# A change to a kernel

A Trainium2 kernel in raw Bass. Each change is traced through the code before it is run; then its result is given, and at the end why.

## The inputs

From the reference program:

~~~python
D_MODEL = 1024
BATCH = 1
SEQ = 512
DEPTH = 2
HEAD_DIM = 64
ROT_DIM = HEAD_DIM // 4
ROPE_THETA = 500000.0
A_GROUPS = ((128, 1), (512, 4), (2048, 16))
A_HEADS = 8
B_HEADS = D_MODEL // (2 * HEAD_DIM)
D_FF = ((8 * D_MODEL // 3 + 255) // 256) * 256
CONV_WIDTH = 3
Q_BLOCK = 128
N_A_LAYERS = DEPTH // 2
N_B_LAYERS = DEPTH - N_A_LAYERS
NORM_EPS = 1e-6
SUBLN_EPS = 1e-5
NEG_INF = -1e30
kernel_name = "yoco_dilated_diffattn_convffn_block"
~~~

The reference program's inputs, by name, type and shape:

~~~text
x: float32 [1, 512, 1024]
c: float32 [1, 1024]
positions: int32 [1, 512]
mod_mix_w: float32 [2, 1024, 3072]
mod_mix_b: float32 [2, 3072]
mod_ffn_w: float32 [2, 1024, 3072]
mod_ffn_b: float32 [2, 3072]
norm_pre_mix: float32 [2, 1024]
norm_post_mix: float32 [2, 1024]
norm_pre_ffn: float32 [2, 1024]
norm_post_ffn: float32 [2, 1024]
ffn_w_gate: float32 [2, 1024, 2816]
ffn_w_up: float32 [2, 1024, 2816]
ffn_conv_w: float32 [2, 3, 2816]
ffn_conv_b: float32 [2, 2816]
ffn_w_down: float32 [2, 2816, 1024]
a_w_qkv: float32 [1, 1024, 4608]
a_w_o: float32 [1, 512, 1024]
kv_norm: float32 [1024]
kv_mod_w: float32 [1024, 2048]
kv_mod_b: float32 [2048]
b_w_k: float32 [1024, 1024]
b_w_v: float32 [1024, 1024]
b_w_q: float32 [1, 1024, 1024]
b_lambda_q1: float32 [1, 64]
b_lambda_k1: float32 [1, 64]
b_lambda_q2: float32 [1, 64]
b_lambda_k2: float32 [1, 64]
b_subln: float32 [1, 128]
b_w_o: float32 [1, 1024, 1024]
~~~

## The kernel

This version passes the check below. Parts that the changes do not touch are left out, as marked.

~~~python
import math
from contextlib import ExitStack
import numpy as np
import concourse.bass as bass
from concourse import mybir
F32 = mybir.dt.float32
F32R = mybir.dt.float32r
BF16 = mybir.dt.bfloat16
I32 = mybir.dt.int32
ALU = mybir.AluOpType
ACT = mybir.ActivationFunctionType
AX = mybir.AxisListType
P = 128
# ... lines 14 to 22 left out
CLASSES = 4
# ... lines 24 to 27 left out
        self.stream, self.k, self.step, self.before = stream, k, step, before
# ... lines 29 to 39 left out
    def done(self, sig, ahead=0):
        return self._number(sig, ahead, 1)
    def here(self, sig, ahead=0):
        event = self.n.get(sig.stream, 0) + ahead
        return sig.sems[event % sig.k], sig.step
    def at(self, stream, k):
        assert self.turn is None or self.per.get(stream, 0) % k == 0, (stream, k)
        return self.n.get(stream, 0) % k
    def passed(self, stream, events=1):
        self.n[stream] = self.n.get(stream, 0) + events
# ... lines 50 to 71 left out
def yoco_trunk(nc, x, c, positions, mod_mix_w, mod_mix_b, mod_ffn_w, mod_ffn_b,
# ... lines 73 to 76 left out
    _, T, D = x.shape
    FF = ffn_w_gate.shape[2]
    DT = D // P
    FT = FF // P
    NT = T // P
    A_INNER = a_w_o.shape[1]
    PAIRS = A_INNER // P
# ... lines 84 to 88 left out
    WARM, WARM_START = 24, 8
    assert (T, D, NT) == (512, 1024, CLASSES) and FT == 22 and PAIRS == 4 and HEADS_B == 8
    MIX, FFN, KV = (0, 3 * DT), (6 * DT, 9 * DT), 12 * DT
    NMOD = 14 * DT
    C_ROW, PRE_MIX, POST_MIX, PRE_FFN, POST_FFN, KVN = 0, DT, 3 * DT, 5 * DT, 7 * DT, 9 * DT
    NVEC = 10 * DT
    CONV = 4 * FT
    with ExitStack() as ctx:
# ... lines 97 to 99 left out
        raw = sb("raw", [P, 3, 1024])
        whi = sb("whi", [P, 3, 1024], F32R)
        wlo = sb("wlo", [P, 3, 1024], F32R)
        mraw = sb("mraw", [P, 2, DT // 2, 2 * P])
        macc = sb("macc", [P, DT, P])
        identf = sb("identf", [P, P])
# ... lines 106 to 123 left out
        tmp = sb("tmp", [P, 4, T])
# ... lines 125 to 134 left out
        with ffn_mem:
            hhi = sb("hhi", [P, DT, T], F32R, ffn_mem)
            hlo = sb("hlo", [P, DT, T], F32R, ffn_mem)
            ghi = sb("ghi", [P, FT, T], F32R, ffn_mem)
            glo = sb("glo", [P, FT, T], F32R, ffn_mem)
        with l0_mem:
            sb("h_area0", [P, 2 * DT, T], F32, l0_mem)
            qhi, qlo, khi0, klo0 = (sb(name, [P, 3, T], F32R, l0_mem) for name in ("qhi", "qlo", "khi0", "klo0"))
            vA = sb("vA", [P, 3, NT, A_INNER], F32, l0_mem)
# ... lines 144 to 146 left out
            oA = sb("oA", [P, PAIRS, NT, P], F32, l0_mem)
            masks = sb("masks", [P, (6 * CLASSES + 2) * P], BF16, l0_mem)
        with ExitStack() as o_mem:
            ohi = sb("ohi", [P, PAIRS, T], F32R, o_mem)
            olo = sb("olo", [P, PAIRS, T], F32R, o_mem)
# ... lines 152 to 185 left out
        buffers_a = token_buffers("a", 8 * 1024)
# ... lines 187 to 193 left out
        ps = pb("ps", [P, 8, T])
# ... lines 195 to 211 left out
        def signal(name, stream, k=1, step=1, before=0):
            return Signal(nc, ctx, name, stream, k, step, before)
        w_landed = signal("w_landed", "chunk", 3, 16)
        hi_ready = signal("hi_ready", "chunk")
        lo_ready = signal("lo_ready", "chunk")
        chunk_used = signal("chunk_used", "chunk")
        acc_free = signal("acc_free", "bank", 3)
        t_ready = signal("t_ready", "tjob")
        t_free = signal("t_free", "tjob", 2)
# ... lines 221 to 223 left out
        maxed = signal("maxed", "unit")
# ... lines 225 to 230 left out
        o_rms = signal("o_rms", "unit1")
        o_normed = signal("o_normed", "unit1")
        roped = signal("roped", "rope")
# ... lines 234 to 239 stand in the diff
        qk_heads = signal("qk_heads", "gsplit")
        qk_rests = signal("qk_rests", "gsplit")
        o_turned = signal("o_turned", "ojob")
        o_split = signal("o_split", "ojob")
# ... lines 244 to 248 left out
        y_done = signal("y_done", "ydone")
# ... lines 250 to 254 left out
        u_ready = signal("u_ready", "tok")
# ... lines 256 to 267 left out
        s_chain = signal("s_chain", "schain")
# ... lines 269 to 293 left out
        m_known = signal("m_known", "m_known")
        m0_summed = signal("m0_summed", "m0_summed")
        stored = signal("stored", "stored", 1, 16)
# ... lines 297 to 302 stand in the diff
            return slice(j * P, (j + 1) * P)
        def by_class(ap):
            return ap.rearrange("p (i c) -> p c i", c=CLASSES)
        def classed(ap):
            return ap.rearrange("p (c i) -> p c i", c=CLASSES)
# ... lines 308 to 311 left out
        def _(sp):
            at = Count(sp)
            def load(src, cols=P):
                sp.wait_ge(*at.done(lo_ready, -3))
                k = src.shape[1]
                dst = raw[:, at.at("chunk", 3), 0:k * cols].rearrange("p (k n) -> p k n", n=cols)
                sp.dma_start(dst, src).then_inc(*at.here(w_landed))
                at.passed("chunk")
            def load_rows(w, kt):
                for k in range(kt):
                    sp.wait_ge(*at.done(lo_ready, -3))
                    sp.dma_start(raw[:, at.at("chunk", 3), :], w[k * P:(k + 1) * P, :]).then_inc(*at.here(w_landed))
                    at.passed("chunk")
            def columns(w, start, cols=P):
                return w[:, bass.ds(start, cols)].rearrange("(k p) n -> p k n", p=P)
            sp.dma_start(rows[C_ROW:C_ROW + DT, 0, :], c[0].rearrange("(r n) -> r n", n=P)).then_inc(*at.here(vec_landed))
            for dst, src in ((PRE_MIX, norm_pre_mix), (POST_MIX, norm_post_mix), (PRE_FFN, norm_pre_ffn), (POST_FFN, norm_post_ffn)):
                sp.dma_start(rows[dst:dst + 2 * DT, 0, :], src.rearrange("l (r n) -> (l r) n", n=P)).then_inc(*at.here(vec_landed))
            sp.dma_start(rows[KVN:KVN + DT, 0, :], kv_norm.rearrange("(r n) -> r n", n=P)).then_inc(*at.here(vec_landed))
# ... lines 331 to 340 stand in the diff
                    sp.dma_start(mstart[:, j], mod_mix_w[0][k0:k0 + D // 2, col:col + 4 * P].rearrange("(k p) n -> p k n", p=P)).then_inc(mods_landed[j].sems[0], 16)
                for n in (2 * half, 2 * half + 1):
                    load_values(0, n)
            def load_pair(pair):
                for g, w in KINDS:
                    load(columns(a_w_qkv[0][:, (g * 3 + w) * A_INNER:(g * 3 + w + 1) * A_INNER], pair * P))
            load_pair(0)
            for g in (1, 2):
                for n in range(DT // 2):
# ... lines 350 to 355 stand in the diff
                    load(columns(ffn_w_gate[layer], ft * P))
                    load(columns(ffn_w_up[layer], ft * P))
                for ft in range(FT):
# ... lines 359 to 371 left out
            for t in range(NT):
                sp.wait_ge(*at.done(x_new))
                sp.dma_start(out[0][t * P:(t + 1) * P, :], x_tok[:, t, :]).then_inc(*at.here(stored))
                at.passed("tok")
                at.passed("stored")
            sp.wait_ge(*at.done(stored, -1))
        @block.tensor
        def _(pe):
            at = Count(pe)
            def product(out_, w, rhs_hi, rhs_lo, first, last):
                slot, cols = w
# ... lines 383 to 385 left out
            def project(rhs, k0, k1, ksteps=DT, first=True, last=True, stride=P, col0=0, done=True, open_=True):
                bank = acc[at.at("bank", 3)]
                slot = at.at("chunk", 3)
                if open_:
                    if first:
                        pe.wait_ge(*at.done(acc_free, -3))
                    pe.wait_ge(*at.done(lo_ready))
                for k in range(k0, k1):
                    mm = product(bank[:], (slot, slice(k * stride + col0, k * stride + col0 + P)), rhs[0](k), rhs[1](k),
                                 first and k == 0, last and k == ksteps - 1)
                if done:
                    mm.then_inc(*at.here(chunk_used))
# ... lines 398 to 400 left out
            def keep_warm(n, bank=None):
                for _ in range(n):
                    pe.matmul((pv_acc if bank is None else bank), identb[:], causal[:], start=True, stop=True)
# ... lines 404 to 424 left out
            def spread_gain(diag):
                pe.wait_ge(*at.done(diag_ready))
                at.passed("diag")
                bank = job()
                job_done(pe.matmul(bank, onesf[:], diag, start=True, stop=True))
            def token_products(hi, lo, slot, t, k, first, last):
                for w, part in ((whi, hi), (wlo, hi), (whi, lo)):
                    for half in range(2):
                        mm = pe.matmul(ps[:, 2 * t + half, :], part[:, k, tile_cols(t)], w[:, slot, half * 512:half * 512 + 512],
                                       start=(first and w is whi and part is hi), stop=(last and part is lo))
                return mm
            def enter(sources, order):
                norms = len(set(order))
                banks, slots = [], []
# ... lines 439 to 442 left out
                def half(b, h, k0=0, k1=DT):
                    cols = slice(2 * P * h, 2 * P * h + 2 * P)
                    hi, lo = sources[b]
                    for k in range(k0, k1):
                        mm = product(banks[b][:, cols], (slots[b], slice(k * P, (k + 1) * P)), hi(k)[:, cols], lo(k)[:, cols],
                                     k == 0, k == DT - 1)
                    return mm
                for h in range(2):
                    seen = -1
                    for n, b in enumerate((0, 2, 1) if norms > 1 else (0, 1, 2)):
# ... lines 453 to 457 left out
                        last = norms > 1 and b == 2 and h == 1
                        mm = half(b, h, 0, DT - 1 if last else DT)
# ... lines 460 to 471 left out
            def turn_x(t):
                pe.wait_ge(*at.done(u_ready, t | 1))
                pe.wait_ge(*at.done(x_rms, t))
                for k in range(DT):
                    col = (k % 2) * 2 * P + (t % 2) * P
                    ins = pe.matmul(ps[:, t // 2 * 4 + k // 2, col:col + P], x_tok[:, t, tile_cols(k)], rdiag[:, t, :],
                                    start=True, stop=True)
                ins.then_inc(*at.here(x_turned, t))
            def token_stage(hi, lo, kt, diags=None, gated=False, norms=True, turn_last=None, lead=1):
# ... lines 481 to 498 left out
                for k in range(kt - 3):
                    if k >= lead:
                        operands(k)
                    for t in range(2 if k < lead else 0, NT):
                        mm = token_products(hi, lo, at.at("chunk", 3), t, k, k == 0, False)
                    mm.then_inc(*at.here(chunk_used))
                    at.passed("chunk")
                slots = [(at.n["chunk"] + b) % 3 for b in range(3)]
                for t in range(NT):
                    for b in range(3):
                        if t == 0:
                            operands(kt - 3 + b, b)
                        mm = token_products(hi, lo, slots[b], t, kt - 3 + b, kt == 3 and b == 0, b == 2)
# ... lines 512 to 515 left out
                    if t < NT - 1:
                        mm.then_inc(*at.here(y_done))
                        at.passed("ydone")
                at.passed("chunk", 3)
                if norms:
                    turn_x(1)
                    pe.wait_ge(*at.done(u_ready, 2))
# ... lines 523 to 554 left out
            def values_chunk(g, c, between=None):
                pe.wait_ge(*at.done(lo_ready))
                if g == 0:
                    pe.wait_ge(*at.done(h_ready, 2 * c + 1))
                slot = at.at("chunk", 3)
                for t in range(NT):
                    if t == 2 and between is not None:
                        between()
                    if g and c == 0:
                        pe.wait_ge(*at.done(v_out, t - NT))
# ... lines 565 to 573 stand in the diff
                mm.then_inc(*at.here(chunk_used))
                at.passed("chunk")
                if c == DT // 2 - 1:
                    at.passed("vout", NT)
            def pair_columns(first, n):
                at.passed("mod", 2 * n)
                pe.wait_ge(*at.done(m_summed, -1))
                columns_of([macc[:, 2 * ((first + j) % 4) + half, :] for j in range(n) for half in range(2)])
# ... lines 582 to 585 left out
            for k in range(DT):
                if k < 4:
                    pe.wait_ge(*at.done(t_free, -1 - k % 2))
# ... lines 589 to 602 left out
            def part(half):
                h = tiles(hhi, hlo)
                bank = ps[:, at.at("abank", 2), :]
                slot = at.at("chunk", 3)
                if half == 0:
                    pe.wait_ge(*at.done(pair_free, -2))
                    pe.wait_ge(*at.done(lo_ready))
                for k in range(half * DT // 2, (half + 1) * DT // 2):
                    mm = product(bank, (slot, slice(k * P, (k + 1) * P)), h[0](k), h[1](k), k == 0, k == DT - 1)
                if half:
                    mm.then_inc(*at.here(chunk_used))
                    at.passed("chunk")
                    at.passed("abank")
            def first_pair():
                for s in range(6):
                    if s < 2:
                        pe.wait_ge(*at.done(v_out, s - NT))
                    part(0)
                    part(1)
            def attend_pair(proj, pair):
                def group_scores(hh, g, cls, passes):
                    r = slice(hh * HEAD_DIM, (hh + 1) * HEAD_DIM)
                    for n in passes:
# ... lines 626 to 628 left out
                        mm = pe.matmul(out_, q[r, g, tile_cols(cls)], k[r, g, keys], start=(n == 0 and (g == 0 or (g, hh) == (1, 1))),
                                       stop=(n == 2), skip_group_check=True)
                    return mm
                def scores_pair(p):
                    if p:
                        pe.wait_ge(*at.done(maxed, 2 * p - 1))
                    for wide, close in ((0, 1), (1, 0)):
                        for n in range(3):
                            group_scores(wide, 0, p, (n,))
                            if wide and n == 0:
                                pe.wait_ge(*at.done(close_done, p))
                            for g in (1, 2):
                                mm = group_scores(close, g, p, (n,))
                        mm.then_inc(*at.here(ps_ready if wide else close_done, p))
                def turn_prob(p, hh):
                    pe.wait_ge(*at.done(exped, 2 * p + hh))
                    src = head_prob(p, hh, proj)
                    turn_tiles([src[:, tile_cols(e)] for e in range(4)])
                    turn_tiles([src[:, tile_cols(e)] for e in (4, 5)])
                def values(p, hh, back):
                    pe.wait_ge(*at.done(t_free, back))
                    pe.wait_ge(*at.done(t_free, back + 1))
                    pe.wait_ge(*at.done(o_out, 2 * p + hh - 1))
# ... lines 652 to 666 stand in the diff
                    scores_pair(0)
                    part(0)
                    part(1)
                    for p in range(CLASSES):
                        turn_prob(p, 0)
                        part(p % 2 if p < 3 else 1)
                        turn_prob(p, 1)
                        values(p, 0, -4)
                        if p < CLASSES - 1:
                            scores_pair(p + 1)
                            part(1 - p % 2)
                            values(p, 1, -2)
                            part(p % 2)
                    pair_columns((6, 8, 12)[pair], (2, 4, 2)[pair])
                    values(3, 1, -3)
# ... lines 682 to 707 stand in the diff
            for g in (1, 2):
                for c in range(DT // 2):
                    values_chunk(g, c)
                    if (g, c) in ((1, 2), (2, 1), (2, 3)):
                        pair_columns({(1, 2): 0, (2, 1): 2, (2, 3): 4}[g, c], 2)
# ... lines 713 to 724 stand in the diff
                for n in range(2 * FT):
                    if n > 2:
                        project(h, 0, DT)
# ... lines 728 to 739 left out
            def head_body(attend, proj, back):
                hk, hq = tiles(khi, klo), tiles(hhi, hlo)
                units = 0
                for s in range(7):
# ... lines 744 to 761 left out
                    if attend and s < 4:
                        n = s
                        L = (n + 1) * P
                        sc = scores_of(s, proj)
                        pe.wait_ge(*at.done(exped, -1 if proj or s == 0 else -2))
# ... lines 767 to 770 left out
                        for comp in range(2):
                            mm = pe.matmul(sc[:, comp, n * P:L], identb[:], causal[:, 3 * P:T], start=False, stop=True)
                        mm.then_inc(*at.here(s_ready))
# ... lines 774 to 782 left out
                    if attend and 3 <= s <= 6:
                        n = s - 3
                        pe.wait_ge(*at.done(t_free, -2 if s < 6 else -1))
                        pe.wait_ge(*at.done(o_out, n - units - 1))
                        for e in range(n + 1):
                            mm = pe.matmul(pv_acc[:, 0:P], aprobT[:, tile_cols(e)], vA1[:, e, :], start=(e == 0), stop=(e == n))
                        mm.then_inc(*at.here(pv_ready, n - units))
# ... lines 790 to 795 left out
            with at.loop(HEADS_B - 2, chunk=3, bank=3, tjob=6, unit=4, unit1=4, turnover=1):
# ... lines 797 to 800 left out
                turn_tiles([osb1[:, t, :] for t in range(NT)])
            token_stage(ohi1, olo1, HEADS_B, (tmp[:, 0, :], tmp[:, 1, :]), turn_last=turn_last_of_b, lead=2)
            ffn(4, False)
# ... lines 804 to 812 stand in the diff
                act.wait_ge(*at.done(t_ready))
                return turned[at.at("tjob", 2)]
            def job_read(ins):
                ins.then_inc(*at.here(t_free))
                at.passed("tjob")
            def spread_gain(half):
                bank = job_ready()
                job_read(act.activation(gb[:, half * T:half * T + T], bank, ACT.Copy))
            def junk(j):
                return tmp[:, 2 * j:2 * j + 2, :].rearrange("p a n -> p (a n)")
            def token_stage(kt, buffers, norms, diags=False):
# ... lines 824 to 836 left out
                def square_y(t):
                    act.wait_ge(*(at.done(chunk_used, 2 - split[0]) if t == NT - 1 else at.done(y_done, t)))
# ... lines 839 to 848 left out
                def fronts(pair, norm, ahead=0):
                    pre, shift = norm[1:]
                    act.wait_ge(*at.done(x_turned, 2 * pair + 1))
                    act.wait_ge(*at.done(n_ready, ahead - 2))
                    slot = (at.n.get("norm", 0) + ahead) % 2
# ... lines 854 to 856 left out
                    ins.then_inc(*at.here(full_front, ahead))
                def heads(pair, norm):
                    hi, slot = norm[0], at.n.get("norm", 0) % 2
# ... lines 860 to 902 left out
            act.wait_ge(*at.done(t_free))
# ... lines 904 to 914 left out
            for t in range(2):
                act.activation(xn0[:, t, :], x_tok[:, t, :], ACT.Copy, scale=X_RMS[:, t:t + 1]).then_inc(*at.here(x_scaled))
                at.passed("x_scaled")
            for k in range(DT):
# ... lines 919 to 921 left out
                act.activation(classed(z0[:, k, :]), by_class(ps[:, 4 + k % 4, :]), ACT.Copy).then_inc(*at.here(z_out, k))
            at.passed("tjob", 8)
            def h_head(k, whole):
                gain, shift = presc[:, k:k + 1], modc[:, MIX[0] + k:MIX[0] + k + 1]
                act.wait_ge(*at.done(m_known, k // 4))
                if whole:
                    act.wait_ge(*at.done(h_ready, k - 3))
                    act.activation(tmp[:, k % 3, :], z0[:, k, :], ACT.Identity, scale=gain, bias=shift)
                act.activation(hhi[:, k, :], z0[:, k, :], ACT.Identity, scale=gain, bias=shift).then_inc(*at.here(h_hi, k))
            def values_chunk(g, c):
# ... lines 932 to 938 stand in the diff
                at.passed("chunk")
                split_head()
            h_head(0, True)
            h_head(1, True)
            split_head(1)
            h_head(2, True)
            h_head(3, True)
            split_head(2)
            act.wait_ge(*at.done(angles_ready))
            for dst, j in ((sinT, 0), (cosT, 1)):
                act.activation(classed(dst[:]), by_class(ang[:, j, :]), ACT.Sin).then_inc(*at.here(sines_ready))
# ... lines 950 to 963 left out
            def read_head_of_o(dst, natural, scale=None):
                bank = job_ready()
                src = classed(bank[:]) if natural is not None else bank[:]
                func = dict(func=ACT.Copy) if scale is None else dict(func=ACT.Copy, scale=scale)
                act.activation(dst, src, **func).then_inc(*at.here(s_chain))
                at.passed("schain")
                at.passed("tjob")
            def head_of_qk(s):
                g, kind = KINDS[s]
                act.wait_ge(*at.done(roped))
                at.passed("rope")
# ... lines 975 to 984 stand in the diff
                    head_of_qk(s)
            def attend_pair(proj, pair):
                def exp(p, hh):
                    src = head_prob(p, hh, proj)
                    act.wait_ge(*at.done(maxed, 2 * p + hh))
                    act.activation(src, src, ACT.Exp, scale=-1.0, bias=nmax[:, hh, p % 2:p % 2 + 1],
                                   accum_out=den[:, p, hh:hh + 1]).then_inc(*at.here(exped, 2 * p + hh))
                def read_prob(hh):
                    for c0, c1 in ((0, 4 * P), (4 * P, 6 * P)):
                        bank = job_ready()
                        job_read(act.activation(probT[:, hh, c0:c1], bank[:, 0:c1 - c0], ACT.Copy))
                def normalised(p, hh):
                    act.wait_ge(*at.done(inv_ready, 2 * p + hh))
                    act.wait_ge(*at.done(pv_ready, 2 * p + hh))
# ... lines 999 to 1004 stand in the diff
                    chunk()
                    for p in range(CLASSES):
                        read_prob(0)
# ... lines 1008 to 1011 left out
                        read_prob(1)
                        normalised(p, 0)
                        if p < CLASSES - 1:
# ... lines 1015 to 1024 stand in the diff
                    at.passed("tjob")
# ... lines 1026 to 1050 stand in the diff
                    read_head_of_o(classed_o(ohi, PAIRS - 1), True)
            def classed_o(a, pair):
                return a[:, pair, :].rearrange("p (i c) -> p c i", c=CLASSES)
            act.preload_act_table(ACT.Exp)
            first_pair()
            for g in (1, 2):
                for c in range(DT // 2):
                    values_chunk(g, c)
# ... lines 1059 to 1065 stand in the diff
                    act.wait_ge(*at.done(chunk_used))
                    act.activation(tmp[:, 0, :], acc[at.at("bank", 3)], ACT.Identity,
                                   bias=convc[:, base + 3 * FT + ft:base + 3 * FT + ft + 1],
                                   scale=convc[:, base + 2 * FT + ft:base + 2 * FT + ft + 1]).then_inc(*at.here(tap_ready))
                    at.passed("chunk")
                    split_head()
                    act.wait_ge(*at.done(acc_free))
                    act.activation(tmp[:, 1, :], tmp[:, 0, :], ACT.Gelu_apprx_tanh).then_inc(*at.here(gelu_ready))
                    act.wait_ge(*at.done(acc_free, 1))
                    act.activation(ghi[:, ft, :], tmp[:, 2, :], ACT.Copy).then_inc(*at.here(g_hi))
# ... lines 1076 to 1084 left out
                for ft in range(FT):
                    feature_tile(ft)
                    if layer == 0 and ft in (12, 13):
                        table = (cosT, sinT)[ft - 12]
                        act.activation(by_class(tmp[:, 3, :]), classed(table[:]), ACT.Copy).then_inc(*at.here(table_natural))
                        act.wait_ge(*at.done(table_natural))
                        act.activation(table[:], tmp[:, 3, :], ACT.Copy).then_inc(*at.here(table_natural, 1))
# ... lines 1092 to 1096 left out
            def head_body(attend, proj, back, head):
                units = 0
                def read_v():
                    act.wait_ge(*at.done(chunk_used))
                    act.activation(vB1, acc[at.at("bank", 3)][:], ACT.Copy).then_inc(*at.here(acc_free))
                for s in range(7):
# ... lines 1103 to 1107 left out
                    if attend and s < 4:
                        n, u = s, s % 2
                        L = (n + 1) * P
                        act.wait_ge(*at.done(maxed))
# ... lines 1112 to 1156 left out
        def _(dve):
# ... lines 1158 to 1162 left out
            def split_rest(ahead=2):
                slot = (at.n.get("chunk", 0) + ahead) % 3
# ... lines 1165 to 1173 left out
            def gain_diagonal(set_, half, diag):
                gains = postg[:, set_ * DT + 4 * half:set_ * DT + 4 * half + 4]
                dve.tensor_tensor(diag.rearrange("p (a b) -> p a b", a=4),
                                  identf[:].rearrange("p (a b) -> p a b", a=1).to_broadcast([P, 4, P]),
                                  gains.rearrange("p (a b) -> p a b", b=1).to_broadcast([P, 4, P]),
                                  ALU.mult).then_inc(*at.here(diag_ready))
                at.passed("diag")
# ... lines 1181 to 1276 left out
            def post_gain(set_, col, gain):
                chain(dve.tensor_tensor(postg[:, set_ * DT:(set_ + 1) * DT], modc[:, col + 2 * DT:col + 3 * DT],
                                        vcol[:, gain:gain + DT], ALU.mult))
# ... lines 1280 to 1421 left out
            def mod_halves(n):
                for _ in range(n):
                    pair, half = divmod(halves_done[0], 2)
                    mod_half(macc, pair % 4, half)
                    halves_done[0] += 1
            def pair_columns(first, n):
                mod_columns(mod_column(first), 2 * n)
# ... lines 1429 to 1432 left out
            def rest_of_chunk():
                at.passed("chunk")
                split_rest()
# ... lines 1436 to 1449 left out
            def attend_pair(proj, pair):
                def maxima(p):
                    dve.wait_ge(*at.done(ps_ready, p))
                    for hh in range(2):
                        dve.tensor_tensor_reduce(head_prob(p, hh, proj), head_scores(hh), head_mask(p, hh), -1.0, 3e38,
                                                 ALU.add, ALU.min, nmax[:, hh, p % 2:p % 2 + 1]).then_inc(*at.here(maxed, 2 * p + hh))
                def inverses(p):
                    for hh in range(2):
                        dve.wait_ge(*at.done(exped, 2 * p + hh))
                        dve.reciprocal(rden[:, p, hh:hh + 1], den[:, p, hh:hh + 1]).then_inc(*at.here(inv_ready, 2 * p + hh))
                def rest_of_o(n, bank):
                    dve.wait_ge(*at.done(s_chain))
                    at.passed("schain")
                    hi, lo = (a[:, n, :].rearrange("p (i c) -> p c i", c=CLASSES) for a in (ohi, olo))
                    return dve.tensor_tensor(lo, classed(bank), hi.bitcast(F32), ALU.subtract)
                if proj:
# ... lines 1466 to 1487 left out
                    inverses(3)
# ... lines 1489 to 1492 left out
                        rest_of_qk(s)
                    rest_of_chunk()
                    at.passed("tjob", 4 * CLASSES)
# ... lines 1496 to 1514 stand in the diff
                    job_read(rest_of_o(PAIRS - 1, job_ready()))
            first_pair()
            for step in range(4, 12):
                values_chunk(step)
            pair_columns(4, 2)
            for pair in range(PAIRS):
                if pair == PAIRS - 1:
# ... lines 1522 to 1532 stand in the diff
            def ffn(layer, pairs, start, gain):
                def tap(t, ft):
                    col = layer * CONV + t * FT + ft
                    return convc[:, col:col + 1]
                def feature_tile(ft):
# ... lines 1538 to 1554 left out
                    dve.wait_ge(*at.done(chunk_used))
                    if ft:
                        dve.wait_ge(*at.done(g_ready, -1))
                    dve.tensor_tensor(tmp[:, 2, :], bank, tmp[:, 1, :], ALU.mult).then_inc(*at.here(acc_free))
# ... lines 1559 to 1564 left out
                    dve.tensor_tensor(glo[:, ft, :], tmp[:, 2, :], ghi[:, ft, :].bitcast(F32), ALU.subtract).then_inc(*at.here(g_ready))
                    at.passed("ff")
                    if ft == SPREADS[0] - 1:
                        if layer:
                            dve.wait_ge(*at.done(t_free, -1))
# ... lines 1570 to 1588 left out
            def rest_of_o(head):
                bank = job_ready()
                dve.wait_ge(*at.done(s_chain))
                at.passed("schain")
                hi, lo = (a[:, bass.ds(head, 1), :].rearrange("p a n -> p (a n)") for a in (ohi1, olo1))
                job_read(dve.scalar_tensor_tensor(lo, bank[:], small[:, SUBG:SUBG + 1], hi.bitcast(F32), ALU.mult, ALU.subtract))
            def join(n):
                L = (n + 1) * P
# ... lines 1597 to 1603 left out
            def head_body(attend, proj, back, head):
                units = 0
                for s in range(8):
                    if attend and 1 <= s <= 3:
                        join(s - 1)
                    if attend and s < 4:
                        L = (s + 1) * P
# ... lines 1611 to 1692 left out
            def token_stage(norms):
                def of_y(t):
                    pool.wait_ge(*at.done(y_summed, t))
                    rms(Y_RMS, Y_SUM, slice(t, t + 1)).then_inc(*at.here(y_rms, t))
                def of_x(t):
                    pool.wait_ge(*at.done(x_summed, t))
                    chain(rms(X_RMS, X_SUM, slice(t, t + 1)))
                    pool.tensor_scalar(rdiag[:, t, :], identf[:], X_RMS[:, t:t + 1], None, ALU.mult).then_inc(*at.here(x_rms, t))
                for t in range(NT):
                    of_y(t)
                    if norms:
                        of_x(t)
                at.passed("tok", NT)
                if norms:
                    at.passed("tokx", NT)
# ... lines 1708 to 1783 left out
~~~

## The check

Each version is built for the chip and then run in the instruction-level simulator with its race detector on. The run must end, and the outputs must be finite and agree with the reference within bounds. A version can fail by a data race, a semaphore race, a deadlock, NaN or inf, wrong values, a read of memory that it has not written, or a refusal by the build. The simulator fills memory that was never written with NaN and refuses most reads of bytes that still belong to an earlier tile.

## Change 1, to the kernel above

~~~diff
--- before.py
+++ after.py
@@ -234,6 +234,7 @@
         pair_free = signal("pair_free", "abank", 2)
         ps_ready = signal("ps_ready", "punit")
         close_done = signal("close_done", "punit")
+        v_landed = signal("v_landed", "vchunk", 2, 16)
         v_ready = signal("v_ready", "vtok")
         v_out = signal("v_out", "vout")
         inv_ready = signal("inv_ready", "unit")
@@ -297,6 +298,8 @@
         KINDS = [(g, w) for g in range(3) for w in (1, 0)]
         VECS, TABLES, ROWS = 6, 7, 6
         V_HALVES = (0, 0, 1, 1, 1, 1, 2, 2, 1, 1, 2, 0)
+        def value_cols(g):
+            return (PAIRS if g == 0 else PAIRS - 1) * P
         def mod_column(pair):
             return FFN[0] + 2 * pair if pair < 12 else MIX[0] + 2 * DT + 2 * (pair - 12)
         def tile_cols(j):
@@ -331,10 +334,23 @@
             sp.dma_start(x_tok[:], x[0].rearrange("(t p) d -> p t d", p=P)).then_inc(*at.here(x_landed))
             def load_values(g, n):
                 sp.wait_ge(*at.done(lo_ready, -3))
-                src = a_w_qkv[0][2 * n * P:(2 * n + 2) * P, (g * 3 + 2) * A_INNER:(g * 3 + 3) * A_INNER]
-                sp.dma_start(raw[:, at.at("chunk", 3), :].rearrange("p (k n) -> p k n", n=A_INNER),
+                first, cols = (g * 3 + 2) * A_INNER, value_cols(g)
+                src = a_w_qkv[0][2 * n * P:(2 * n + 2) * P, first:first + cols]
+                sp.dma_start(raw[:, at.at("chunk", 3), 0:2 * cols].rearrange("p (k n) -> p k n", n=cols),
                              src.rearrange("(k p) n -> p k n", p=P)).then_inc(*at.here(w_landed))
                 at.passed("chunk")
+            def load_last_values(c):
+                sp.wait_ge(*at.done(lo_ready, -3))
+                for g in (1, 2):
+                    first = (g * 3 + 2) * A_INNER + (PAIRS - 1) * P
+                    src = a_w_qkv[0][4 * c * P:(4 * c + 4) * P, first:first + P].rearrange("(k p) n -> p k n", p=P)
+                    dst = raw[:, at.at("chunk", 3), :].rearrange("p (k g n) -> p k g n", k=4, g=2)[:, :, g - 1, :]
+                    if g == 1:
+                        sp.dma_start(dst, src).then_inc(*at.here(v_landed))
+                    else:
+                        sp.dma_start(dst, src).then_inc(*at.here(w_landed))
+                at.passed("chunk")
+                at.passed("vchunk")
             for half in range(2):
                 for j in range(4 * half, 4 * half + 4):
                     col, k0 = half * 4 * P + (D if j % 4 > 1 else 0), j % 2 * (D // 2)
@@ -350,6 +366,8 @@
                     load_values(g, n)
             for pair in range(1, PAIRS):
                 load_pair(pair)
+            for half in range(2):
+                load_last_values(half)
             load_rows(a_w_o[0], PAIRS)
             def load_ffn(layer):
                 def gate_up(ft):
@@ -565,9 +583,9 @@
                         if g == 1 and t < 2:
                             pe.wait_ge(*at.done(pair_free, t - 2))
                     for k in (2 * c, 2 * c + 1):
-                        w = slice(k % 2 * A_INNER, k % 2 * A_INNER + A_INNER)
+                        w = slice(k % 2 * value_cols(g), (k % 2 + 1) * value_cols(g))
                         for n, (a, b) in enumerate(((hhi, whi), (hhi, wlo), (hlo, whi))):
-                            mm = pe.matmul(ps[:, t, :], a[:, k, tile_cols(t)], b[:, slot, w], start=(k == 0 and n == 0), stop=(k == DT - 1 and n == 2))
+                            mm = pe.matmul(ps[:, t, 0:value_cols(g)], a[:, k, tile_cols(t)], b[:, slot, w], start=(k == 0 and n == 0), stop=(k == DT - 1 and n == 2))
                     if c == DT // 2 - 1 and t < NT - 1:
                         mm.then_inc(*at.here(v_ready))
                         at.passed("vtok")
@@ -652,15 +670,38 @@
                     cols = slice(hh * HEAD_DIM, (hh + 1) * HEAD_DIM)
                     vcols = slice(pair * P + hh * HEAD_DIM, pair * P + (hh + 1) * HEAD_DIM)
                     wide, close = [vA[:, 0, e, vcols] for e in range(4)], [vA[:, g, p, vcols] for g in (1, 2)]
+                    if not proj:
+                        pe.wait_ge(*at.done(v_out, p - NT))
                     for e, v in enumerate(close + wide if hh else wide + close):
                         mm = pe.matmul(pv_acc[:, cols], probT[:, hh, tile_cols(e)], v, start=(e == 0), stop=(e == 5))
                     mm.then_inc(*at.here(pv_ready, 2 * p + hh))
-                def turn_o(n):
-                    pe.wait_ge(*at.done(o_split, -1))
+                def turn_o(n, bank):
                     for t in range(NT):
-                        ins = pe.transpose(ps[:, 1, tile_cols(t)], oA[:, n, t, :], identf[:])
+                        ins = pe.transpose(ps[:, bank, tile_cols(t)], oA[:, n, t, :], identf[:])
                     ins.then_inc(*at.here(o_turned))
                     at.passed("ojob")
+                def last_values(p):
+                    if p:
+                        pe.wait_ge(*at.done(v_out, p - 1 - NT))
+                    else:
+                        pe.wait_ge(*at.done(lo_ready))
+                        pe.wait_ge(*at.done(lo_ready, 1))
+                    for k in range(DT):
+                        slot = (at.n["chunk"] + k // 4) % 3
+                        w = slice(k % 4 * 2 * P, (k % 4 + 1) * 2 * P)
+                        for n, (a, b) in enumerate(((hhi, whi), (hhi, wlo), (hlo, whi))):
+                            mm = pe.matmul(ps[:, 0, 0:2 * P], a[:, k, tile_cols(p)], b[:, slot, w], start=(k == 0 and n == 0), stop=(k == DT - 1 and n == 2))
+                        if p == NT - 1 and k % 4 == 3:
+                            mm.then_inc(*at.here(chunk_used, k // 4))
+                    if p < NT - 1:
+                        mm.then_inc(*at.here(v_ready))
+                        at.passed("vtok")
+                    else:
+                        at.passed("chunk", 2)
+                def lead_of_a(t, k):
+                    pe.wait_ge(*at.done(lo_ready, k))
+                    pe.wait_ge(*at.done(o_split, k - 3 if t else -1))
+                    token_products(ohi, olo, (at.n["chunk"] + k) % 3, t, k, k == 0, False)
                 at.passed("gsplit", 6)
                 pe.wait_ge(*at.done(qk_rests, -1))
                 if proj:
@@ -682,26 +723,44 @@
                 else:
                     for b in range(2):
                         pe.wait_ge(*at.done(pair_free, -1 - b))
+                    at.passed("vout", NT)
                     scores_pair(0)
-                    turn_o(0)
+                    last_values(0)
                     scores_pair(1)
-                    for p in range(CLASSES):
-                        keep_warm(1, ps[:, 0, :])
-                        turn_prob(p, 0)
-                        if p:
-                            values(p - 1, 1, -5 if p == 3 else -4)
-                        else:
-                            keep_warm(2, ps[:, 0, :])
-                        turn_prob(p, 1)
-                        if p < CLASSES - 2:
-                            scores_pair(p + 2)
-                        values(p, 0, -4)
-                        if p < CLASSES - 2:
-                            turn_o(p + 1)
-                        elif p == CLASSES - 2:
-                            pair_columns(14, 2)
-                    keep_warm(2, ps[:, 0, :])
+                    turn_prob(0, 0)
+                    last_values(1)
+                    turn_prob(0, 1)
+                    values(0, 0, -4)
+                    scores_pair(2)
+                    values(0, 1, -2)
+                    turn_prob(1, 0)
+                    last_values(2)
+                    turn_prob(1, 1)
+                    last_values(3)
+                    values(1, 0, -4)
+                    scores_pair(3)
+                    pair_columns(14, 2)
+                    values(1, 1, -3)
+                    turn_prob(2, 0)
+                    turn_o(0, 1)
+                    turn_o(1, 0)
+                    turn_prob(2, 1)
+                    values(2, 0, -4)
+                    pe.wait_ge(*at.done(maxed, 7))
+                    turn_o(2, 4)
+                    lead_of_a(1, 0)
+                    values(2, 1, -2)
+                    turn_prob(3, 0)
+                    lead_of_a(1, 1)
+                    for diag in (tmp[:, 2, :], tmp[:, 3, :]):
+                        spread_gain(diag)
+                    turn_prob(3, 1)
+                    lead_of_a(1, 2)
+                    values(3, 0, -6)
+                    lead_of_a(0, 0)
+                    lead_of_a(0, 1)
                     values(3, 1, -2)
+                    lead_of_a(0, 2)
                 at.passed("unit", 2 * CLASSES)
                 at.passed("punit", CLASSES)
             first_pair()
@@ -713,12 +772,39 @@
             pe.wait_ge(*at.done(v_out, -1))
             for pair in range(PAIRS):
                 attend_pair(pair < PAIRS - 1, pair)
-            for b in range(2):
-                pe.wait_ge(*at.done(pair_free, -1 - b))
-            def turn_last_of_a():
+            def output_of_a():
+                slots = [(at.n["chunk"] + k) % 3 for k in range(PAIRS)]
+                def products(t, k):
+                    return token_products(ohi, olo, slots[k], t, k, k == 0, k == PAIRS - 1)
                 pe.wait_ge(*at.done(o_out, -1))
                 turn_tiles([oA[:, PAIRS - 1, t, :] for t in range(NT)])
-            token_stage(ohi, olo, PAIRS, (tmp[:, 2, :], tmp[:, 3, :]), turn_last=turn_last_of_a)
+                last_bank = at.at("tjob", 2)
+                early, late = (3, 2) if last_bank else (2, 3)
+                pe.wait_ge(*at.done(t_free, -2))
+                products(early, 0)
+                products(early, 1)
+                pe.wait_ge(*at.done(t_free, -1))
+                products(late, 0).then_inc(*at.here(chunk_used))
+                products(early, 2)
+                products(late, 1).then_inc(*at.here(chunk_used, 1))
+                pe.wait_ge(*at.done(lo_ready, 3))
+                products(0, 3).then_inc(*at.here(y_done))
+                at.passed("ydone")
+                products(1, 3).then_inc(*at.here(y_done))
+                at.passed("ydone")
+                if late == 2:
+                    products(2, 2).then_inc(*at.here(chunk_used, 2))
+                products(2, 3).then_inc(*at.here(y_done))
+                at.passed("ydone")
+                turn_x(0)
+                if late == 3:
+                    products(3, 2).then_inc(*at.here(chunk_used, 2))
+                products(3, 3).then_inc(*at.here(chunk_used, 3))
+                at.passed("chunk", PAIRS)
+                turn_x(1)
+                pe.wait_ge(*at.done(u_ready, 2))
+                keep_warm(WARM, ps[:, 4, :])
+            output_of_a()
             def ffn(pairs, norms):
                 h = tiles(hhi, hlo)
                 enter((h, h, h), (0, 0, 0))
@@ -804,9 +890,12 @@
         @block.scalar
         def _(act):
             at = Count(act)
-            def split_head(ahead=2):
+            def split_head(ahead=2, values_too=False):
                 slot = (at.n.get("chunk", 0) + ahead) % 3
                 act.wait_ge(*at.done(w_landed, ahead))
+                if values_too:
+                    act.wait_ge(*at.done(v_landed))
+                    at.passed("vchunk")
                 act.wait_ge(*at.done(chunk_used, ahead - 3))
                 act.activation(whi[:, slot, :], raw[:, slot, :], ACT.Copy).then_inc(*at.here(hi_ready, ahead))
             def job_ready():
@@ -932,7 +1021,7 @@
                 if c == DT // 2 - 1:
                     for t in range(NT):
                         act.wait_ge(*at.done(v_ready if t < NT - 1 else chunk_used))
-                        act.activation(vA[:, g, t, :], ps[:, t, :], ACT.Copy).then_inc(*at.here(v_out))
+                        act.activation(vA[:, g, t, 0:value_cols(g)], ps[:, t, 0:value_cols(g)], ACT.Copy).then_inc(*at.here(v_out))
                         if t < NT - 1:
                             at.passed("vtok")
                         at.passed("vout")
@@ -975,10 +1064,10 @@
                 act.activation((khi0 if kind else qhi)[:, g, :], qkB[:, 2 * g + kind, :], ACT.Copy,
                                **(dict() if kind else dict(scale=SCORE_SCALE))).then_inc(*at.here(qk_heads))
                 at.passed("gsplit")
-            def chunk():
+            def chunk(values_too=False):
                 act.wait_ge(*at.done(chunk_used))
                 at.passed("chunk")
-                split_head()
+                split_head(2, values_too)
             def first_pair():
                 for s in range(6):
                     chunk()
@@ -999,6 +1088,7 @@
                     cols = slice(hh * HEAD_DIM, (hh + 1) * HEAD_DIM)
                     act.activation(oA[:, pair, p, cols], pv_acc[:, cols], ACT.Copy,
                                    scale=rden[:, p, hh:hh + 1]).then_inc(*at.here(o_out, 2 * p + hh))
+                last = pair == PAIRS - 2
                 if proj:
                     exp(0, 0)
                     exp(0, 1)
@@ -1015,10 +1105,10 @@
                             exp(p + 1, 0)
                             exp(p + 1, 1)
                             if p != 1:
-                                chunk()
+                                chunk(last and p == 2)
                             normalised(p, 1)
                             if p == 1:
-                                chunk()
+                                chunk(last)
                         if p == 2:
                             for s in range(5):
                                 head_of_qk(s)
@@ -1026,25 +1116,53 @@
                     head_of_qk(5)
                     normalised(3, 1)
                 else:
+                    def head_of_o(n, bank):
+                        act.wait_ge(*at.done(o_turned))
+                        act.activation(classed_o(ohi, n), classed(ps[:, bank, :]), ACT.Copy).then_inc(*at.here(s_chain))
+                        at.passed("schain")
+                        at.passed("ojob")
+                    def last_values(p):
+                        act.wait_ge(*(at.done(v_ready) if p < NT - 1 else at.done(chunk_used, 1)))
+                        act.activation(vA[:, 1:3, p, (PAIRS - 1) * P:PAIRS * P], ps[:, 0, 0:2 * P].rearrange("p (g n) -> p g n", g=2),
+                                       ACT.Copy).then_inc(*at.here(v_out))
+                        if p < NT - 1:
+                            at.passed("vtok")
+                        at.passed("vout")
                     exp(0, 0)
                     exp(0, 1)
-                    for p in range(CLASSES):
-                        read_prob(0)
-                        if p < CLASSES - 1:
-                            exp(p + 1, 0)
-                        if p:
-                            normalised(p - 1, 1)
-                        read_prob(1)
-                        if p < CLASSES - 1:
-                            exp(p + 1, 1)
-                        normalised(p, 0)
-                        if p < CLASSES - 1:
-                            act.wait_ge(*at.done(o_turned))
-                            act.activation(classed_o(ohi, p), classed(ps[:, 1, :]), ACT.Copy).then_inc(*at.here(s_chain))
-                            at.passed("schain")
-                            at.passed("ojob")
-                        if p == CLASSES - 2:
-                            at.passed("tjob")
+                    last_values(0)
+                    read_prob(0)
+                    exp(1, 0)
+                    last_values(1)
+                    read_prob(1)
+                    exp(1, 1)
+                    normalised(0, 0)
+                    normalised(0, 1)
+                    read_prob(0)
+                    exp(2, 0)
+                    last_values(2)
+                    read_prob(1)
+                    exp(2, 1)
+                    last_values(3)
+                    normalised(1, 0)
+                    at.passed("tjob")
+                    normalised(1, 1)
+                    read_prob(0)
+                    exp(3, 0)
+                    head_of_o(0, 1)
+                    read_prob(1)
+                    exp(3, 1)
+                    head_of_o(1, 0)
+                    normalised(2, 0)
+                    head_of_o(2, 4)
+                    chunk()
+                    normalised(2, 1)
+                    chunk()
+                    read_prob(0)
+                    spread_gain(0)
+                    spread_gain(1)
+                    read_prob(1)
+                    normalised(3, 0)
                     normalised(3, 1)
                 at.passed("unit", 2 * CLASSES)
                 if not proj:
@@ -1059,7 +1177,7 @@
             at.passed("tjob", 3)
             for pair in range(PAIRS):
                 attend_pair(pair < PAIRS - 1, pair)
-            token_stage(PAIRS, buffers_a, [(hhi, 1, FFN[0])], True)
+            token_stage(PAIRS, buffers_a, [(hhi, 1, FFN[0])])
             def ffn(layer, pairs):
                 def feature_tile(ft):
                     base = layer * CONV
@@ -1496,19 +1614,27 @@
                     pair_columns((6, 8, 12)[pair], (2, 4, 2)[pair])
                 else:
                     maxima(0)
+                    inverses(0)
                     maxima(1)
-                    for p in range(CLASSES):
-                        inverses(p)
-                        if p < 2:
-                            mod_halves(1)
-                        at.passed("tjob", 4)
-                        if p < CLASSES - 2:
-                            maxima(p + 2)
-                        if p < CLASSES - 1:
-                            rest_of_o(p, ps[:, 1, :]).then_inc(*at.here(o_split))
-                            at.passed("ojob")
-                        if p == CLASSES - 2:
-                            pair_columns(14, 2)
+                    mod_halves(1)
+                    inverses(1)
+                    maxima(2)
+                    mod_halves(1)
+                    inverses(2)
+                    maxima(3)
+                    at.passed("tjob", 8)
+                    pair_columns(14, 2)
+                    dve.wait_ge(*at.done(t_free, -1))
+                    post_gain(0, MIX[0], POST_MIX)
+                    for n, bank in enumerate((1, 0, 4)):
+                        rest_of_o(n, ps[:, bank, :]).then_inc(*at.here(o_split))
+                        at.passed("ojob")
+                    gain_diagonal(0, 0, tmp[:, 2, :])
+                    gain_diagonal(0, 1, tmp[:, 3, :])
+                    rest_of_chunk()
+                    rest_of_chunk()
+                    inverses(3)
+                    at.passed("tjob", 8 + 2)
                 at.passed("unit", 2 * CLASSES)
                 at.passed("punit", CLASSES)
                 if not proj:
@@ -1522,11 +1648,6 @@
                     pre_scale(1, FFN[0], PRE_FFN)
                     post_gain(1, FFN[0], POST_FFN)
                 attend_pair(pair < PAIRS - 1, pair)
-            dve.wait_ge(*at.done(t_free, -1))
-            post_gain(0, MIX[0], POST_MIX)
-            gain_diagonal(0, 0, tmp[:, 2, :])
-            gain_diagonal(0, 1, tmp[:, 3, :])
-            at.passed("tjob", 2)
             token_stage(PAIRS, buffers_a, [(hhi, hlo, 1, FFN[0])])
             def mod_start(pair):
                 return MIX[1] + 2 * pair if pair < 12 else KV + 2 * (pair - 12)
~~~

### Trace

1. The hunks in order.
- `v_landed`: a new DMA signal, stream `vchunk`, 2 semaphores, step 16.
- `value_cols(g)`: 512 for g=0, 384 for g=1,2.
- SP: `load_values` narrows. `load_last_values(c)` fills one `raw` slot with two DMAs and comes before `load_rows(a_w_o[0], PAIRS)`.
- PE: `values_chunk` narrows. `values` gains a `v_out` wait. `turn_o` takes a bank and loses its `o_split` wait. `last_values` (bank 0) and `lead_of_a` are new. The last pair is reordered, and `output_of_a` replaces `token_stage`.
- Act: `split_head`/`chunk` gain `values_too`, the last pair is reordered, and `spread_gain` moves into it.
- DVE: the last pair is reordered, with `post_gain` and `gain_diagonal` moved in and two `rest_of_chunk` added.

2. Narrow value chunks. `raw[:, slot, 0:768]` is loaded, but `split_head` copies all 1024 columns. Is 768:1024 unwritten? The four g=0 chunks and the six of `load_pair(0)` fill all three slots in full first, so the tail is stale but written. PE reads k%2*384 up to 768 at most. Act writes `vA[:, g, t, 0:384]`, and pairs 0..2 read below 384.

3. Last value chunks. The layout is (k=4, g=2, n=128) = 1024. The DMAs cover g=1 and g=2 and together fill the slot. The weight slice `k % 4 * 2 * P` gives 256 columns, g1 then g2. The output is `ps[:, 0, 0:256]`, 1 KiB of one bank. Act copies it to `vA[:, 1:3, p, 384:512]`, shapes [P,2,128] on both sides.

4. Which `chunk()` splits them? `chunk` passes i, then splits with ahead=2, so it splits i+3. Number the six chunks projected in pair 2 as 0..5; last values are 6 and 7, rows of `a_w_o` 8..11. PE finishes chunk 3 with the second half-part of p=1 and chunk 4 at p=2. Act's `chunk(last)` at p==1 passes 3 and splits 6; `chunk(last and p == 2)` passes 4 and splits 7. Both wait `w_landed` and `v_landed`. Passing 5 splits 8, in lines left out, and needs no extra wait. Each DMA in flight has its own semaphore, so a partial count cannot satisfy either wait.

5. Are `hhi`/`hlo` intact for `last_values`? `o_mem` opens after `l0_mem` closes, so `ohi` may well lie over `hhi`; the allocator lines are left out. Taking that worst case, the first `ohi` write is Act's `head_of_o(0, 1)`, which follows Act's `last_values(3)`. That waits `done(chunk_used, 1)`, the last matmul reading `hhi`/`hlo`. `olo` writes wait `s_chain` after that. Even the aliased case is ordered.

6. Bank 0. `last_values(p)` waits `v_out` event p-1 (`vout` was advanced by 4, so p-1-NT is right). `turn_o(1, 0)` overwrites bank 0 with no `v_out` wait for event 3. Is it ordered? PE's preceding `values(1, 1, -3)` waits `o_out` 2, from `normalised(1, 0)`. Act runs that after `last_values(3)`, and the Trainium skill's TensorE page calls ACT a strict FIFO, with no overtaking. That orders the read before the write.

7. Other banks. `turn_o(0, 1)`: bank 1 was released by the two `pair_free` waits. `turn_o(2, 4)` and `lead_of_a(1, ·)` on banks 2 and 3 follow `done(maxed, 7)`, the last score read. `lead_of_a(0, ·)` on banks 0 and 1 waits `o_split` -1, so all three o banks have been read by Act and DVE. No group is open twice in one bank.

8. Transposition jobs, from 0 in the last pair: PE has 0-7 for p=0,1; 8 for `pair_columns`; 9-12 for p=2; 13,14; gains 15,16; 17,18. `values` waits: (0,0,-4) 0,1; (0,1,-2) 2,3; (1,0,-4) 4,5; (1,1,-3) at n=9 gives 6,7; (2,0,-4) at 13 gives 9,10; (2,1,-2) 11,12; (3,0,-6) at 19 gives 13,14; (3,1,-2) 17,18. All match. Act passes one job between 7 and 9 and reads the gains after 13,14. DVE counts 8+1+10 = 19.

9. `probT[:, hh]` reuse: Act's `read_prob` for p+1 always follows `normalised(p, hh)`, which waits `pv_ready`. `nmax`: `maxima(2)` follows `inverses(1)`, and `maxima(3)` follows `inverses(2)`, so old biases are consumed. Score tiles for p=2 and 3 come after `turn_prob(0, 1)` and `turn_prob(1, 1)`, so a two-deep prob buffer is safe.

10. Deadlock? PE `last_values(1)` needs Act's `last_values(0)`, which needs exp(0,·) and `maxima(0)`: available. Act `read_prob(1)` after `last_values(1)` meets PE `turn_prob(0, 1)`. Act `last_values(3)` precedes `normalised(1, 0)`, as PE does. Job 10 needs `t_free` 8: DVE reaches `pair_columns` after `inverses(2)` and `maxima(3)`; `scores_pair(3)` precedes PE's job 8. `lead_of_a(1, 0)` needs row 8 (split in pair 2) and `o_split` 0. `lead_of_a(1, 1)` needs chunk 9: Act's `chunk()` waits chunk 6 used, DVE's `rest_of_chunk` follows the diagonals. `values(2, 1)` needs `o_out` 4, before that `chunk()`. `inverses(3)` comes after DVE's chunks and exp(3,1) is already issued. The chain runs out.

11. Values dependency: `values(p)` waits `v_out` event p, so close columns of class p exist; the wide ones are group 0, written in full.

12. `output_of_a`. Tokens 0 and 1 have k=0..2 from the leads; `early` and `late` get 0..3. Row 0 is released after `products(late, 0)`, row 1 after `products(late, 1)`, row 2 after the last `products(·, 2)` in either branch, row 3 at the end. Row 3 (`lo_ready` 3) needs only row 0's release, already issued. `olo[:, 3]` is covered by `t_free` -1. `y_done` is raised three times and token 3 is signalled by the last `chunk_used`. `turn_x(0)` waits `u_ready` 1, for tokens whose products are already issued. Act's exact split order inside `token_stage` is left out.

13. Moved gains. `post_gain(0, ...)` reads columns completed by `pair_columns(14, 2)` just before. `tmp[:, 2:4]` and `gb` are now written while pair 3 still has probabilities live. Does `head_prob` or `gb` share such memory? Both definitions are left out; no printed line shows an overlap.

14. No fault follows from the printed lines. The riskiest new access is bank 0's overwrite by `turn_o(1, 0)`, closed by `pe.wait_ge(*at.done(o_out, 2 * p + hh - 1))` in `values(1, 1)`. Residual risk is the unseen placement of `gb` and the probabilities, and Act's token stage. The forecast is that the version passes.

Verdict before the run: it passes the check (chance of passing: 77 in 100).

### Result

The version passed the check. It also gave the right result on a Trainium2 chip.

## Why change 1 passed

A near version deadlocked:

~~~text
DeadlockException: Deadlock detected!
simulate(): machine quiescent with 13 timeline(s) still parked — deadlock:
  Core 0: ACT waits for PE, PE waits for DVE, DVE waits for ACT.
  The program has branches, so an instruction said to be still to come may never run.
  Core 0: ACT is stuck at I-8124 (EventSemaphore, just before kernel.py:930): chunk_used (Sem105) is 40 and must be >= 42. PE I-2911 (Matmult, kernel.py:403) would add 1, but comes 114 instructions after I-2792, where PE is stuck; 148 more instructions would add to it.
[cut]
~~~

From that version to this one:

~~~diff
--- before.py
+++ after.py
@@ -787,5 +787,5 @@
                 products(late, 0).then_inc(*at.here(chunk_used))
                 products(early, 2)
-                products(late, 1)
+                products(late, 1).then_inc(*at.here(chunk_used, 1))
                 pe.wait_ge(*at.done(lo_ready, 3))
                 products(0, 3).then_inc(*at.here(y_done))
@@ -794,10 +794,10 @@
                 at.passed("ydone")
                 if late == 2:
-                    products(2, 2)
+                    products(2, 2).then_inc(*at.here(chunk_used, 2))
                 products(2, 3).then_inc(*at.here(y_done))
                 at.passed("ydone")
                 turn_x(0)
                 if late == 3:
-                    products(3, 2)
+                    products(3, 2).then_inc(*at.here(chunk_used, 2))
                 products(3, 3).then_inc(*at.here(chunk_used, 3))
                 at.passed("chunk", PAIRS)
~~~

The place most easily broken is the bookkeeping in `output_of_a`. It replaces `token_stage` with hand-ordered products, yet ends with `at.passed("chunk", PAIRS)`. The rule comes from the code: `chunk_used` is one semaphore counting chunks, so each passed chunk needs exactly one increment from PE.

Before this stage, 4 + 6 + 8 + 18 + 2 = 38 chunks are used, the last two released in `last_values`. The four rows must bring the count to 42. They do: `products(late, 0)`, `products(late, 1)`, the late token's `products(·, 2)` in whichever branch runs, and `products(3, 3)`. Each sits on the last product that reads its row. The Trainium skill's TensorE page says matmuls complete in program order, so one increment there also covers the earlier reads, including those of `lead_of_a`.

The near version lacked the increments for rows 1 and 2. Its count stopped at 38 + 2 = 40, and ACT parked on 42, exactly as printed. That wait is likely token 3's in `square_y`, `at.done(chunk_used, 2 - split[0])`, since a later split would have needed 41 first. DVE then waits for ACT and PE for DVE, while PE's next increment lies 114 instructions beyond its stuck point. The message names the engines but not PE's and DVE's exact waits.

The trace in hindsight. The forecast was right. Step 12 decided it: it placed all four row releases, "in either branch", and noted that token 3 is signalled by the last `chunk_used`. It did not total the semaphore; 38 before and 42 after agrees with it. Step 10's finding that the chain runs out holds too.

Steps 9 and 13 leaned on left-out placement of the probabilities and `gb`. The clean run of the race detector and the correct outputs settle those doubts for this version, as they do the token stage's unseen split order in step 12. Step 6 rests on ACT's order, and that run raised no objection.

To carry over. When a loop that released one weight chunk per trip is unrolled into a hand-made order across tokens, count the increments against the `passed` total in every branch. Check also that each increment sits on the last product reading that chunk.
